# A change to a kernel

A Trainium2 kernel in raw Bass. Each change is traced through the code before it is run; then its result is given, and at the end why.

## The inputs

From the reference program:

~~~python
D_MODEL = 1024
BATCH = 1
SEQ = 256
DEPTH = 1
DEC_BATCH = 1
DEC_SEQ = 64
PAST_LEN = 128
CHUNK = 64
SSM_HEADS = 16
SSM_HEAD_DIM = 64
D_SSM = SSM_HEADS * SSM_HEAD_DIM
SSM_GROUPS = 2
D_STATE = 128
CONV_W = 4
D_CONV = D_SSM + 2 * SSM_GROUPS * D_STATE
SSD_CHUNK = CHUNK
ATT_HEADS = 8
ATT_HEAD_DIM = 64
D_ATT = ATT_HEADS * ATT_HEAD_DIM
LEFT_CHUNKS = 8
ATT_LEFT = LEFT_CHUNKS * CHUNK
BAND = ATT_LEFT + CHUNK
REL_CLIP = 128
ATT_SCALE = ATT_HEAD_DIM ** -0.5
D_MIX = D_SSM + D_ATT
D_IN_PROJ = D_SSM + D_CONV + SSM_HEADS + 3 * D_ATT
N_EXPERTS = 32
TOP_K = 4
D_FF = D_MODEL
SWIGLU_ALPHA = 1.702
SWIGLU_LIMIT = 7.0
MOE_BLOCK = 128
EPS = 1e-5
kernel_name = "hybrid_ssd_chunkattn_moe_stream_step"
_drawn_inputs = setup_inputs
def setup_inputs(seed: int = 0) -> dict:
    key = jax.random.key(seed)
    ks = jax.random.split(key, 25)
    f32 = jnp.float32
    nrm = lambda k, shape, s: jax.random.normal(k, shape, f32) * s
    att_rows = min(ATT_LEFT, PAST_LEN)
    dt0 = jnp.exp(jax.random.uniform(ks[10], (DEPTH, SSM_HEADS), f32, math.log(1e-3), math.log(1e-1)))
    return {
        'x_prompt': nrm(ks[0], (BATCH, SEQ, D_MODEL), 1.0),
        'x_sample': nrm(ks[1], (DEC_BATCH, DEC_SEQ, D_MODEL), 1.0),
        'cache_k': nrm(ks[2], (DEPTH, DEC_BATCH, att_rows, ATT_HEADS, ATT_HEAD_DIM), 1.0),
        'cache_v': nrm(ks[3], (DEPTH, DEC_BATCH, att_rows, ATT_HEADS, ATT_HEAD_DIM), 1.0),
        'state_conv': nrm(ks[4], (DEPTH, DEC_BATCH, CONV_W - 1, D_CONV), 1.0),
        'state_ssm': nrm(ks[5], (DEPTH, DEC_BATCH, SSM_HEADS, SSM_HEAD_DIM, D_STATE), 0.1),
        'norm_mix_g': 1.0 + nrm(ks[6], (DEPTH, D_MODEL), 0.02),
        'w_in': nrm(ks[7], (DEPTH, D_MODEL, D_IN_PROJ), D_MODEL ** -0.5),
        'conv_w': nrm(ks[8], (DEPTH, CONV_W, D_CONV), CONV_W ** -0.5),
        'conv_b': nrm(ks[9], (DEPTH, D_CONV), 0.02),
        'dt_bias': dt0 + jnp.log(-jnp.expm1(-dt0)),
        'a_log': jnp.log(jax.random.uniform(ks[11], (DEPTH, SSM_HEADS), f32, 1.0, 16.0)),
        'd_skip': 1.0 + nrm(ks[12], (DEPTH, SSM_HEADS), 0.1),
        'ssm_norm_g': 1.0 + nrm(ks[13], (DEPTH, D_SSM), 0.02),
        'att_norm_g': 1.0 + nrm(ks[14], (DEPTH, D_ATT), 0.02),
        'rel_bias_table': nrm(ks[15], (DEPTH, ATT_HEADS, 2 * REL_CLIP + 1), 0.1),
        'w_out': nrm(ks[16], (DEPTH, D_MIX, D_MODEL), D_MIX ** -0.5),
        'norm_ffn_g': 1.0 + nrm(ks[17], (DEPTH, D_MODEL), 0.02),
        'w_router': nrm(ks[18], (DEPTH, D_MODEL, N_EXPERTS), D_MODEL ** -0.5),
        'b_router': nrm(ks[19], (DEPTH, N_EXPERTS), 0.01),
        'w_gate_up': nrm(ks[20], (DEPTH, N_EXPERTS, D_MODEL, 2 * D_FF), D_MODEL ** -0.5),
        'b_gate_up': nrm(ks[21], (DEPTH, N_EXPERTS, 2 * D_FF), 0.02),
        'w_down': nrm(ks[22], (DEPTH, N_EXPERTS, D_FF, D_MODEL), D_FF ** -0.5),
        'b_down': nrm(ks[23], (DEPTH, N_EXPERTS, D_MODEL), 0.02),
        'norm_final_g': 1.0 + nrm(ks[24], (D_MODEL,), 0.02),
    }
def setup_inputs(seed=0):
    import zlib
    import numpy as np
    out = dict(_drawn_inputs(seed))
    spreads = {}
    factors = {'b_gate_up': 6.84, 'b_down': 7.736, 'norm_final_g': 2.837}
    for name, (base, spread) in spreads.items():
        noise = np.random.default_rng([zlib.crc32(name.encode()), seed]).standard_normal(out[name].shape)
        drawn = base * np.exp(spread * noise) if base else spread * noise
        out[name] = jnp.asarray(drawn.astype(out[name].dtype))
    for name, factor in factors.items():
        out[name] = (out[name] * factor).astype(out[name].dtype)
    return out
~~~

## The kernel

This version passes the check below. Parts that the changes do not touch are left out, as marked.

~~~python
import numpy as np
import concourse.bass as bass
from concourse import mybir
from contextlib import ExitStack
D = 1024
SP, SS = 256, 64
HEADS, P_HEAD, NSTATE, GROUPS = 16, 64, 128, 2
D_SSM = HEADS * P_HEAD
D_CONV = D_SSM + 2 * GROUPS * NSTATE
TAPS = 4
AH, AD = 8, 64
D_ATT = AH * AD
# ... lines 13 to 16 left out
NE, TOPK, F = 32, 4, 1024
# ... lines 18 to 20 left out
ROWS = [128, 128, 64]
NT = 3
# ... lines 23 to 25 left out
TC = 320
KD = D // 128
# ... lines 28 to 32 left out
CAP = 64
HALF = 512
# ... lines 35 to 43 left out
KEYS = ([128], [128, 128], [PAST, SS])
MAX_BLOCKS = NE + TC * TOPK // CAP
# ... lines 46 to 48 left out
def build(nc, x_prompt, x_sample, cache_k, cache_v, state_conv, state_ssm,
# ... lines 50 to 54 left out
    f32, i32, u32, f32r, bf16 = (mybir.dt.float32, mybir.dt.int32, mybir.dt.uint32, mybir.dt.float32r,
# ... lines 56 to 58 left out
    X = mybir.AxisListType.X
    ctx = ExitStack()
    with ctx:
        def sb(name, shape, dt=f32):
            return ctx.enter_context(nc.sbuf_tensor(name, shape, dt))
# ... lines 64 to 66 left out
        r1 = sb("r1", [128, 3072])
        r2 = sb("r2", [128, 2584])
        r3 = sb("r3", [128, 3912])
        r4 = sb("r4", [128, 3876])
# ... lines 71 to 77 stand in the diff
        gprev = sb("gprev", [128, NT])
        nbk = sb("nbk", [128, 4, NE])
        bej = sb("bej", [128, 2])
        before = sb("before", [1, NE], i32)
        blocks = sb("blocks", [1, 1], i32)
        expert_of = sb("expert_of", [1, 128], i32)
        place_of = sb("place_of", [1, 128], i32)
# ... lines 85 to 90 left out
        xb2 = sb("xb2", [128, 3, D], bf16)
        place = sb("place", [128, 128 * NT], f32r)
        sel = sb("sel", [128, CAP], bf16)
        pm = sb("pm", [128, NT, 128], bf16)
        spare = sb("spare", [128, 928])
        b_gu3 = sb("b_gu3", [128, 2 * D], bf16)
        yy2 = sb("yy2", [128, 2, HALF], f32r)
# ... lines 98 to 105 left out
        x = view(r1, 0, NT, D)
        z = view(r1, 0, NT, D)
# ... lines 108 to 112 left out
        mixS = late_slot[:, 0:8 * TC].rearrange("p (k n) -> p k n", n=TC)
        mixA = late_slot[:, 8 * TC:12 * TC].rearrange("p (k n) -> p k n", n=TC)
        s_out = (late_slot[:, 2560:3584].rearrange("p (c n) -> p c n", n=NSTATE), view(r2, 1536, 8, NSTATE))
        pad = view(r3, 0, CT, HC + 3)
        xs = view(r3, 0, NT, D)
        bt = view(r3, 3072, NT, 256)
        xn = view(r3, 0, NT, D)
        ot = xn[:, :, 0:D_ATT]
# ... lines 121 to 123 left out
        eq = r4[:, 0:NT * TOPK * NE].rearrange("p (t k e) -> p t k e", k=TOPK, e=NE)
# ... lines 125 to 128 left out
        ck = view(e2, 0, D_ATT)
        cv = view(e2, 512, D_ATT)
        ckT = view(e2, 1024, 4, PAST)
        sq = ck
# ... lines 133 to 139 stand in the diff
        pT = view(r6, 3072, 8, 128)
        scratch = view(r6, 3072, D)
        dau = view(r6, 0, 8, 128)
        ee2 = (view(r6, 1024, 8, 128), view(e3, 0, 8, 128))
        xdt2 = (view(r6, 2048, 8, P_HEAD), view(e3, 1024, 8, P_HEAD))
        xw2 = (view(r6, 2560, 8, P_HEAD), view(e3, 1536, 8, P_HEAD))
        yo = view(r6, 3072, 8, P_HEAD)
        gm = view(r6, 3584, GROUPS, 128)
        hfT = (view(r6, 0, KD, 128), view(r6, 1024, KD, 128), view(r6, 2048, KD, SS))
        squares = view(r2, 0, D)
        xe = view(r6, 0, HALF)
        xt = view(r6, 512, 4, 2, CAP)
        ug = view(r6, 1024, HALF)
        sg = view(r6, 1536, HALF)
        uu = view(r6, 2048, HALF)
        ac = view(r6, 2560, HALF)
        at = view(r6, 3072, 4, 2, CAP)
        xb = [view(r4, 384, 1536).bitcast(bf16).rearrange("p (a n) -> p a n", a=3),
              view(r4, 1920, 1536).bitcast(bf16).rearrange("p (a n) -> p a n", a=3),
              xb2]
        gates4 = view(r6, 3584, NT, 4, NE)
        b_gu = view(r5, 0, 2, D)
        b_dn = view(r5, 2048, HALF)
        xrest = view(r2, 1536, D)
        gfin = view(r2, 512, D)
        lgp = (view(r2, 1024, 128), view(r2, 1152, 128), view(r2, 1280, SS))
        chosen01 = view(r2, 1408, NE)
        ident = sb("ident", [128, 128])
        identb = sb("identb", [128, 128], bf16)
# ... lines 169 to 178 stand in the diff
        gmix, gffn, gout, cb = par[:, 0:8], par[:, 8:16], par[:, 16:28], par[:, 28:40]
        cw = par[:, 40:88].rearrange("p (j c) -> p c j", j=TAPS)
        gffn4 = sb("gffn4", [128, 2, 4])
# ... lines 182 to 192 left out
        stat = sb("stat", [128, 24])
        mx = sb("mx", [128, 4])
        sm = sb("sm", [128, 4])
        rs = sb("rs", [128, 4])
# ... lines 197 to 203 stand in the diff
        table_d = nc.dram_tensor("bias_table_clipped", (AH, 383), f32)
        names = """consts gain_in head_in late_in eps_ready par_mm par_ready cvhist_in ext_out bias_in sraw_in gfin_in ssq xnorm
            hT_mm hT_ready hist_mm hist_ev ck_mm ck_ready sraw_mm sraw_ev proj_mm proj_ev conv_done silu_done dt_mm t2_mm t2_dve
# ... lines 207 to 213 stand in the diff
            vchain achain pchain""".split()
        s = {n: sem(n) for n in names}
        x_in = [sem(f"x_in{t}") for t in range(NT)]
# ... lines 217 to 219 left out
        def bank(b, rows=128):
            return PS[0:rows, b, :]
        def bc(ap, *shape):
            return ap.to_broadcast(list(shape))
# ... lines 224 to 230 left out
        def _(sp):
# ... lines 232 to 246 left out
            sp.dma_start(x[0:SS, 2, :], x_sample[0, :, :]).then_inc(x_in[2], 16)
# ... lines 248 to 256 left out
            def load_expert(e, c):
# ... lines 258 to 261 left out
                rows = w[bass.ds(e, 1)].rearrange("a (h p k) n -> p (a h) k n", h=2, p=128)
# ... lines 263 to 267 left out
            sp.wait_ge(s["route_ready"], 1)
            used = ["gs_used", "gs_used1", "gs_used2", "gu_mm", "ds_used", "d_mm"]
            with sp.Fori(1, NE) as e:
                first = sp.value_load(before[0:1, bass.ds(e, 1)], min_val=1, max_val=MAX_BLOCKS)
# ... lines 272 to 274 left out
            for t in range(2):
                sp.wait_ge(s["fin_ready"], t + 1)
                sp.dma_start(y_prompt[0, 128 * t:128 * t + 128, :], xn[:, t, :]).then_inc(s["y_out"], 16)
            sp.wait_ge(s["fin_ready"], 3)
            sp.dma_start(y_sample[0, :, :], xn[0:SS, 2, :]).then_inc(s["y_out"], 16)
# ... lines 280 to 284 left out
        def _(pool):
            g = nc.gpsimd
            npc = [0]
            def step(ins):
# ... lines 289 to 305 stand in the diff
            step(g.tensor_copy(identb[:, :], ident[:, :]))
            step(g.tensor_tensor(row_of[:, :], ident[:, 0:NE], ident[:, 2 * NE:3 * NE], ALU.add))
            step(g.tensor_tensor(row_of[:, :], row_of[:, :], ident[:, 3 * NE:4 * NE], ALU.add))
            step(g.tensor_tensor(stack[:, :], row_of[:, :], ident[:, NE:2 * NE], ALU.add))
            step(g.memset(pad[:, :, 0:3], 0.0))
            step(g.memset(hT[:, :, 256:259], 0.0))
            g.memset(stat[:, :], 1.0).then_inc(s["consts"], 1)
# ... lines 313 to 336 left out
            def bias_rows(m, arrived):
                for part in PART_ROWS:
                    pool.dma_start(b_gu[part:part + NE, m, :], b_gate_up[0][:, D * m:D * m + D]).then_inc(arrived, 16)
# ... lines 340 to 358 left out
            for m in range(2):
                raw, parts = b_gu[:, m, :], b_gu3[:, D * m:D * m + D]
                pool.wait_ge(s["b_hi"], 2 * m + 1)
                step(g.memset(parts[NE:2 * NE], 0.0))
                for low in PART_ROWS[1:]:
                    step(g.tensor_tensor(raw[low:128], raw[low:128], parts[low:128], ALU.subtract))
                    last = g.tensor_copy(parts[low:128], raw[low:128])
                    if low < PART_ROWS[-1]:
# ... lines 367 to 383 stand in the diff
        @block.scalar
        def _(act):
            a = nc.scalar
            ac_n = [0]
            def step(ins):
                ac_n[0] += 1
                ins.then_inc(s["achain"], 1)
                act.wait_ge(s["achain"], ac_n[0])
# ... lines 392 to 402 left out
            a.activation(stat[:, 11:12], stat[:, 10:11], ACT.Sqrt)
            for t in range(NT):
                rows = ROWS[t]
                act.wait_ge(x_in[t], 16)
                step(a.activation(scratch[0:rows], x[0:rows, t, :], ACT.Square, accum_out=stat[0:rows, t:t + 1]))
                a.activation(stat[0:rows, 3 + t:4 + t], stat[0:rows, t:t + 1], ACT.Sqrt,
                             scale=1.0 / D, bias=stat[0:rows, 10:11]).then_inc(s["ssq"], 1)
# ... lines 410 to 417 left out
            def copy_rows(dst, t, cols, b, func=ACT.Copy):
                if t < 2:
                    return a.activation(dst[:, t, cols], PS[:, b, :], func)
                for q in range(2):
                    last = a.activation(dst[0:SS, t, cols.start + 256 * q:cols.start + 256 * q + 256],
# ... lines 423 to 432 left out
            step(a.activation(alog[:, :], alog[:, :], ACT.Exp))
            step(a.activation(dtt[:, :, :], dta[:, :, :], ACT.Exp, scale=-1.0))
            a.activation(dtt[:, :, :], dtt[:, :, :], ACT.Ln, bias=1.0).then_inc(s["ln_done"], 1)
            for h in range(2):
                for t in range(NT):
                    n = CT + NT * h + t
                    act.wait_ge(s["proj_mm"], n + 1)
                    copy_rows(z, t, slice(512 * h, 512 * h + 512), n % 4, ACT.Silu).then_inc(s["proj_ev"], 1)
# ... lines 441 to 447 left out
            def values_out(t):
                copy_rows(vt, t, slice(0, 512), lane()).then_inc(s["lane_ev"], 1)
            def keys_out(t):
                a.activation(kt[0:ROWS[t], t, :], PS[0:ROWS[t], lane(), :], ACT.Copy).then_inc(s["lane_ev"], 1)
            def mixed(t, k, b, at):
                return a.activation(mixS[:, k, TCOL[t]:TCOL[t] + ROWS[t]], PS[:, b, at:at + ROWS[t]], ACT.Identity,
                                    scale=gout[:, k:k + 1])
# ... lines 455 to 461 left out
            def decays(t):
                rows = ROWS[t]
                act.wait_ge(s["gt_mm"], t + 1)
                a.activation(edec[0:rows, t, 0:32], PS[0:rows, 0, 0:32], ACT.Exp)
                a.activation(edec[:, t, 32:48], PS[:, 0, 32:48], ACT.Exp).then_inc(s["ed_ready"], 1)
            def segments_exp(i):
# ... lines 468 to 471 left out
                a.activation(ee2[i % 2][0:rows, :, 0:rows], seg_ps(PS, rows), ACT.Exp).then_inc(s["seg_exp"], 1)
            def norm_ssd(t):
# ... lines 474 to 478 left out
                a.activation(ss, ss, ACT.Sqrt, scale=1.0 / 512, bias=stat[0:rows, 10:11]).then_inc(s["sqrt2"], 1)
            def norm_att(t):
# ... lines 481 to 484 left out
                a.activation(ss, ss, ACT.Sqrt, scale=1.0 / 512, bias=stat[0:rows, 10:11]).then_inc(s["sqrt5"], 1)
            def attended_out(t):
                rows = ROWS[t]
                act.wait_ge(s["att_mm"], t + 1)
                for c in range(4):
                    last = a.activation(mixA[:, c, TCOL[t]:TCOL[t] + rows], PS[:, 7, 128 * c:128 * c + rows],
                                        ACT.Identity, scale=gout[:, 8 + c:9 + c])
                last.then_inc(s["mixA_ready"], 1)
            def exponents(i):
                t, rows = i // 2, ROWS[i // 2]
                nk = (128, 256, PAST + SS)[t]
                act.wait_ge(s["mx_ready"], i + 1)
                for h in range(4):
                    last = a.activation(sc[0:rows, h, 0:nk], sc[0:rows, h, 0:nk], ACT.Exp,
# ... lines 499 to 527 left out
            for q in range(4):
                act.dma_start(bias[:, 2 * q:2 * q + 2, :], bass.AP(
# ... lines 530 to 542 left out
            for q in range(2):
                a.activation(z[0:SS, 2, 512 * q:512 * q + 512], z[0:SS, 2, 512 * q:512 * q + 512], ACT.Identity,
                             scale=stat[0:SS, 18 + q:19 + q]).then_inc(s["mixn"], 1)
            exponents(1)
            act.wait_ge(s["rows_in"], 3 * 16)
            a.activation(b_gu3[:, 0:D], b_gu[:, 0, :], ACT.Copy).then_inc(s["b_hi"], 1)
# ... lines 549 to 554 left out
            a.activation(yy2[:, 0, :], b_dn, ACT.Copy).then_inc(s["b_hi"], 1)
            a.activation(b_gu3[:, D:2 * D], b_gu[:, 1, :], ACT.Copy).then_inc(s["b_hi"], 1)
# ... lines 557 to 565 left out
            def mean_square(t):
                rows = ROWS[t]
                act.wait_ge(s["out_ev"], (12, 14, OUT_PARTS)[t])
                step(a.activation(squares[0:rows], x[0:rows, t, :], ACT.Square, accum_out=stat[0:rows, t:t + 1]))
                a.activation(stat[0:rows, 3 + t:4 + t], stat[0:rows, t:t + 1], ACT.Sqrt,
                             scale=1.0 / D, bias=stat[0:rows, 10:11]).then_inc(s["sqrt3"], 1)
            def high_parts(t):
# ... lines 573 to 580 stand in the diff
                a.activation(hfT[t][:, 4:8, :], PS[:, hf_banks(t)[1], :].rearrange("p (k n) -> p k n", k=4)[:, :, 0:rows],
                             ACT.Copy).then_inc(s["hf_act"], 1)
            mean_square(0)
# ... lines 584 to 601 stand in the diff
            a.activation(xe, bank(3), ACT.Copy).then_inc(s["xe_ev"], 1)
            act.wait_ge(s["gates_mm"], 1)
            a.activation(place[:, 0:TC], PS[:, 4, 0:TC], ACT.Copy).then_inc(s["c_ready"], 1)
            act.wait_ge(s["route_ready"], 1)
            total = act.value_load(blocks[0:1, 0:1], min_val=NE, max_val=MAX_BLOCKS)
            with act.Fori(0, total) as b:
                act.wait_ge(s["g_ready"], b + 1)
                a.activation(sg, ug, ACT.Sigmoid, scale=ALPHA).then_inc(s["sig_ready"], 1)
                act.wait_ge(s["ct_mm"], b + 1)
                act.wait_ge(s["comb_mm"], 6 * b + 6)
                a.activation(place[:, :], PS[:, 5, 0:128 * NT], ACT.Copy).then_inc(s["c_ready"], 1)
                act.wait_ge(s["xe_mm"], b + 2)
                a.activation(xe, bank(3), ACT.Copy).then_inc(s["xe_ev"], 1)
# ... lines 615 to 617 left out
                a.activation(yy2[:, 0, :], bank(2), ACT.Copy).then_inc(s["yy_ready"], 1)
            for t in range(NT):
                act.wait_ge(s["o_ev"], 6 * total + 2 * t + 4)
                step(a.activation(r6[0:ROWS[t], 0:D], x[0:ROWS[t], t, :], ACT.Square,
                                  accum_out=stat[0:ROWS[t], t:t + 1]))
                a.activation(stat[0:ROWS[t], 3 + t:4 + t], stat[0:ROWS[t], t:t + 1], ACT.Sqrt,
                             scale=1.0 / D, bias=stat[0:ROWS[t], 10:11]).then_inc(s["sqrt4"], 1)
        @block.vector
        def _(dve):
            v = nc.vector
            vc = [0]
            def step(ins):
                vc[0] += 1
                ins.then_inc(s["vchain"], 1)
                dve.wait_ge(s["vchain"], vc[0])
            dve.wait_ge(s["consts"], 1)
            v.memset(stat[:, 10:11], EPS).then_inc(s["eps_ready"], 1)
# ... lines 635 to 637 left out
            def normalised(t):
                rows = ROWS[t]
                dve.wait_ge(s["ssq"], t + 1)
                step(v.reciprocal(stat[0:rows, 6 + t:7 + t], stat[0:rows, 3 + t:4 + t]))
                v.tensor_scalar(x[0:rows, t, :], x[0:rows, t, :], stat[0:rows, 6 + t:7 + t], None, ALU.mult)\
                    .then_inc(s["xnorm"], 1)
            normalised(0)
            for i in range(6):
# ... lines 646 to 649 left out
                v.tensor_tensor(hT[:, 4 * h:4 * h + 4, HCOL[t]:HCOL[t] + rows],
                                PS[:, i, :].rearrange("p (k n) -> p k n", k=4)[:, :, 0:rows],
                                bc(gmix[:, 4 * h:4 * h + 4].unsqueeze(2), 128, 4, rows), ALU.mult)\
# ... lines 653 to 655 left out
            v.tensor_copy(ext[:, 256:383], bc(tab[:, 2 * CLIP:NREL], AH, 127)).then_inc(s["ext_out"], 1)
# ... lines 657 to 659 left out
            for c in range(CT):
                dve.wait_ge(s["proj_ev"], c + 1)
                step(v.tensor_copy(pad[:, c, 259:262], prevT[:, c, :]))
                step(v.tensor_scalar(conv[:, c, :], pad[:, c, 0:HC], cw[:, c, 0:1], cb[:, c:c + 1], ALU.mult, ALU.add))
                for j in range(1, TAPS):
                    ins = v.scalar_tensor_tensor(conv[:, c, :], pad[:, c, j:j + HC], cw[:, c, j:j + 1],
                                                 conv[:, c, :], ALU.mult, ALU.add)
# ... lines 667 to 679 left out
            for t in range(NT):
                step(v.tensor_tensor(dA[0:ROWS[t], t, :], PS[0:ROWS[t], 4, 16 * t:16 * t + 16],
                                     dtb[0:ROWS[t], :], ALU.add))
# ... lines 683 to 737 left out
            for i in range(6):
# ... lines 739 to 749 left out
                if t:
# ... lines 751 to 753 left out
                    v.tensor_tensor(hh, hh, heads(6, 128), ALU.add).then_inc(s["yb_free"], 1)
# ... lines 755 to 759 left out
                v.tensor_tensor(zh, acc[0:rows], zh, ALU.mult).then_inc(s["y_ev"], 1)
# ... lines 761 to 785 left out
            def attended(i):
                t, hg, rows = i // 2, i % 2, ROWS[i // 2]
                dve.wait_ge(s["pv_mm"], i + 1)
                v.tensor_tensor(ot[0:rows, t, 256 * hg:256 * hg + 256].rearrange("p (h b d) -> p b h d", b=2, d=AD),
                                PS[0:rows, 6, 0:256].rearrange("p (b h d) -> p b h d", b=2, d=AD),
                                bc(rs[0:rows, :].rearrange("p (b h) -> p b h", b=2).unsqueeze(3), rows, 2, 2, AD),
                                ALU.mult).then_inc(s["o_ready"], 1)
# ... lines 793 to 798 left out
            def add_ssd(n):
# ... lines 800 to 805 left out
                add_part(t, h, 7, stat[:, 12 + 3 * t + gg:13 + 3 * t + gg] if t < 2 else None)
            def add_att(n):
# ... lines 808 to 810 left out
                add_part(t, h, att_bank(n), stat[:, 14 + 3 * t:15 + 3 * t])
            def add_part(t, h, b, scale):
                if t < 2:
                    xx = x[:, t, 512 * h:512 * h + 512]
                    last = v.scalar_tensor_tensor(xx, bank(b), scale, xx, ALU.mult, ALU.add)
                else:
                    for q in range(2):
                        xx = x[0:SS, 2, 512 * h + 256 * q:512 * h + 256 * q + 256]
                        part = PS[64 * q:64 * q + SS, b, 0:256]
                        if scale is None:
                            last = v.tensor_tensor(xx, xx, part, ALU.add)
                        else:
                            last = v.scalar_tensor_tensor(xx, part, scale[64 * q:64 * q + SS], xx, ALU.mult, ALU.add)
# ... lines 824 to 833 left out
            v.reciprocal(stat[0:SS, 18:20], stat[0:SS, 18:20]).then_inc(s["rec2"], 1)
# ... lines 835 to 850 left out
            step(v.reciprocal(stat[:, 14:15], stat[:, 14:15]))
# ... lines 852 to 859 left out
            step(v.tensor_tensor(yy2[:, 1, :], b_dn, yy2[:, 0, :].bitcast(f32), ALU.subtract))
            dve.wait_ge(s["sqrt5"], 2)
            step(v.reciprocal(stat[:, 17:18], stat[:, 17:18]))
# ... lines 863 to 866 left out
            def rstd(t):
                rows = ROWS[t]
                dve.wait_ge(s["sqrt3"], t + 1)
                return v.reciprocal(stat[0:rows, 6 + t:7 + t], stat[0:rows, 3 + t:4 + t])
            def normalised_rows(t):
# ... lines 872 to 877 stand in the diff
                    dve.wait_ge(s["hf_mm"], 2 * t + h + 1)
                    last = v.tensor_copy(hfT[t][:, 4 * h:4 * h + 4, :],
                                         PS[:, hf_banks(t)[h], :].rearrange("p (k n) -> p k n", k=4)[:, :, 0:rows])
                last.then_inc(s["hf_dve"], 1)
            def partial_logits(t):
                dve.wait_ge(s["lgp_mm"], t + 1)
                v.tensor_copy(lgp[t], PS[:, lgt_bank(t), 0:ROWS[t]]).then_inc(s["pl_ready"], 1)
            def logits_max(t):
                rows = ROWS[t]
                dve.wait_ge(s["lgt_mm"], t + 1)
                step(v.scalar_tensor_tensor(lg[0:rows, t, :], PS[0:rows, lgt_bank(t), 256:256 + NE], stat[0:rows, 6 + t:7 + t],
                                            brt[0:rows, :], ALU.mult, ALU.add))
                step(v.max(m8[:, t, :], lg[:, t, :]))
            def top_four(t):
                rows = ROWS[t]
                step(v.max_index(i8[:, t, :], m8[:, t, :], lg[:, t, :]))
                step(v.tensor_copy(ix[:, t, :], i8[:, t, :]))
                step(v.tensor_tensor(eq[:, t, :, :], bc(iota[:, 0:NE].unsqueeze(1), 128, TOPK, NE),
                                     bc(ix[:, t, 0:TOPK].unsqueeze(2), 128, TOPK, NE), ALU.is_equal))
# ... lines 897 to 905 stand in the diff
            step(rstd(0))
            normalised_rows(0)
            turned(0)
# ... lines 909 to 938 stand in the diff
            positions(2, 3, PS[:, 5, 0:NE])
            def one_hots(b, e, j):
                v.tensor_copy(pcur[:, :], pg[:, bass.ds(e, 1), 0:NT].rearrange("p a n -> p (a n)"))\
                    .then_inc(s["pcur_ready"], 1)
# ... lines 943 to 949 stand in the diff
            def gathered(b):
                dve.wait_ge(s["xt_mm"], b + 1)
                v.tensor_tensor(xt, bank(3).rearrange("p (c h n) -> p c h n", c=4, h=2),
                                bc(gffn4[:, :, :].rearrange("p h c -> p c h").unsqueeze(3), 128, 4, 2, CAP),
                                ALU.mult).then_inc(s["xt_ev"], 1)
            def accumulate(n, t):
                rows = ROWS[t]
# ... lines 957 to 995 stand in the diff
            gathered(0)
            total = dve.value_load(blocks[0:1, 0:1], min_val=NE, max_val=MAX_BLOCKS)
            dve.wait_ge(s["c_ready"], 1)
            for low in (NE, 3 * NE):
                v.tensor_tensor(place[low:low + NE, 0:TC], PS[low:low + NE, 4, 0:TC],
                                place[low:low + NE, 0:TC].bitcast(f32), ALU.subtract).then_inc(s["gates_held"], 1)
            dve.wait_ge(s["gates_held"], 2)
            dve.sem_inc(s["yyl_ready"], 1)
            with dve.Fori(0, total) as b:
                e = dve.value_load(expert_of[0:1, bass.ds(b, 1)], min_val=0, max_val=NE - 1)
                e_next = dve.value_load(expert_of[0:1, bass.ds(b + 1, 1)], min_val=0, max_val=NE - 1)
                j_next = dve.value_load(place_of[0:1, bass.ds(b + 1, 1)], min_val=0, max_val=TC // CAP - 1)
# ... lines 1008 to 1010 left out
                dve.wait_ge(s["ct_mm"], b + 1)
# ... lines 1012 to 1017 left out
                v.tensor_tensor(sg, sg, ug, ALU.mult).then_inc(s["glu_ready"], 1)
# ... lines 1019 to 1022 left out
                v.scalar_tensor_tensor(ac, uu, 1.0, sg, ALU.add, ALU.mult).then_inc(s["act_ready"], 1)
                accumulate(6 * b, 2)
                dve.wait_ge(s["o_ev"], 6 * b + 8)
                v.tensor_copy(gprev[:, :], pg[:, bass.ds(e, 1), NT:2 * NT].rearrange("p a n -> p (a n)"))\
# ... lines 1027 to 1029 left out
                v.tensor_tensor(yy2[:, 1, :], bank(2), yy2[:, 0, :].bitcast(f32), ALU.subtract)\
# ... lines 1031 to 1035 left out
            for t in range(NT):
                rows = ROWS[t]
                dve.wait_ge(s["sqrt4"], t + 1)
                step(v.reciprocal(stat[0:rows, 6 + t:7 + t], stat[0:rows, 3 + t:4 + t]))
                v.scalar_tensor_tensor(xn[0:rows, t, :], x[0:rows, t, :], stat[0:rows, 6 + t:7 + t],
                                       gfin[0:rows], ALU.mult, ALU.mult).then_inc(s["fin_ready"], 1)
        @block.tensor
        def _(pe):
            mm = nc.tensor.matmul
            def tr(out, in_):
                k = in_.shape[0]
                return nc.tensor.transpose(out, in_, ident[0:k, 0:k])
# ... lines 1048 to 1072 left out
            def features(w, m):
                def emit(b):
                    for k in range(KD):
                        last = mm(PS[:, b, 0:HC], w[:, k, 128 * m:128 * m + 128], hT[:, k, :],
# ... lines 1077 to 1339 left out
            def turn_rows(t):
                rows = ROWS[t]
                pe.wait_ge(s["out_ev"], (12, 14, OUT_PARTS)[t])
                for h in range(2):
# ... lines 1344 to 1346 left out
                    last.then_inc(s["hf_mm"], 1)
            def partial_logits(t):
                pe.wait_ge(s["hf_dve"], t + 1)
                if t < 2:
                    pe.wait_ge(s["hf_act"], t + 1)
                for j in range(2):
                    for q in range(4):
                        last = mm(PS[32 * q:32 * q + NE, lgt_bank(t), 0:ROWS[t]], wr[:, 2 * q + j, :], hfT[t][:, 2 * q + j, :],
                                  start=(j == 0), stop=(j == 1))
                last.then_inc(s["lgp_mm"], 1)
            def logits(t):
                pe.wait_ge(s["pl_ready"], t + 1)
                mm(PS[0:ROWS[t], lgt_bank(t), 256:256 + NE], lgp[t], stack[:, :], start=True, stop=True).then_inc(s["lgt_mm"], 1)
# ... lines 1360 to 1382 left out
            for k in range(8):
                last = tr(PS[:, 7, 64 * k:64 * k + 64], z[0:SS, 2, 128 * k:128 * k + 128])
# ... lines 1385 to 1416 left out
            pe.wait_ge(s["out_ev"], 13)
            att_part(4)
            logits(0)
# ... lines 1420 to 1443 stand in the diff
                                      xb[t][:, part, 512 * h:512 * h + 512], start=(t == 0 and part == 0),
                                      stop=(t == NT - 1 and part == 2))
                last.then_inc(s["xe_mm"], 1)
            def turn(b):
                pe.wait_ge(s["xe_ev"], b + 1)
# ... lines 1449 to 1451 left out
            def places(b):
                for t in range(NT):
                    last = mm(PS[:, 5, 128 * t:128 * t + 128], pm[:, t, :], identb[:, :], start=True, stop=True)
                last.then_inc(s["ct_mm"], 1)
            def combine(b, t):
                if t == 0:
# ... lines 1458 to 1472 stand in the diff
                last = tr(PS[0:1, 7, 128 * c:128 * c + 128], bej[:, c:c + 1])
            last.then_inc(s["bej_mm"], 1)
            turn(0)
            places(0)
            pe.wait_ge(s["gates_ready"], 1)
            for t in range(NT):
                last = tr(PS[:, 4, TCOL[t]:TCOL[t] + ROWS[t]], gates4[0:ROWS[t], t, :, :].rearrange("p a e -> p (a e)"))
            last.then_inc(s["gates_mm"], 1)
            pe.wait_ge(s["brow_ready"], 2)
            pe.wait_ge(s["route_ready"], 1)
            total = pe.value_load(blocks[0:1, 0:1], min_val=NE, max_val=MAX_BLOCKS)
            with pe.Fori(0, total) as b:
                e = pe.value_load(expert_of[0:1, bass.ds(b, 1)], min_val=0, max_val=NE - 1)
                pe.wait_ge(s["xt_ev"], b + 1)
                pe.wait_ge(s["sel_ready"], b + 1)
                for m in range(2):
                    for h in range(2):
# ... lines 1490 to 1497 stand in the diff
                        k = 2 * c + kk
                        for h in range(2):
                            last = mm(PS[64 * h:64 * h + 64, m, :], xt[:, k % 4, k // 4, :],
                                      w[:, kk, D * m + 512 * h:D * m + 512 * h + 512],
# ... lines 1502 to 1508 left out
                    else:
# ... lines 1510 to 1512 left out
                        combine(b - 1, 2)
# ... lines 1514 to 1526 left out
                for c in range(DN_CHUNKS):
# ... lines 1528 to 1530 left out
                    for kk in range(4):
                        for h in range(2):
                            last = mm(PS[64 * h:64 * h + 64, 2, :], at[:, kk, c, :],
# ... lines 1534 to 1536 left out
            for t in range(NT):
                combine(total - 1, t)
# ... lines 1539 to 1543 left out
    return v.rearrange("p (n k) -> p n k", k=4)[:, :, c]
def lane_bank(n):
    return (7, 1)[n % 2]
def att_bank(n):
# ... lines 1548 to 1553 stand in the diff
    v = PS[0:rows, 2:4, 0:4 * rows]
    return v.rearrange("p b (h n) -> p b h n", n=rows)
_INS = ['x_prompt', 'x_sample', 'cache_k', 'cache_v', 'state_conv', 'state_ssm',
        'norm_mix_g', 'w_in', 'conv_w', 'conv_b', 'dt_bias', 'a_log', 'd_skip', 'ssm_norm_g',
        'att_norm_g', 'rel_bias_table', 'w_out', 'norm_ffn_g', 'w_router', 'b_router',
        'w_gate_up', 'b_gate_up', 'w_down', 'b_down', 'norm_final_g']
_OUTS = [(1, SP, D), (1, SS, D), (1, 1, SP, AH, AD), (1, 1, SP, AH, AD), (1, 1, TAPS - 1, D_CONV),
         (1, 1, HEADS, P_HEAD, NSTATE), (1, 1, SS, AH, AD), (1, 1, SS, AH, AD), (1, 1, TAPS - 1, D_CONV),
# ... lines 1562 to 1578 left out
~~~

## The check

Each version is built for the chip and then run in the instruction-level simulator with its race detector on. The run must end, and the outputs must be finite and agree with the reference within bounds. A version can fail by a data race, a semaphore race, a deadlock, NaN or inf, wrong values, a read of memory that it has not written, or a refusal by the build. The simulator fills memory that was never written with NaN and refuses most reads of bytes that still belong to an earlier tile.

## Change 1, to the kernel above

~~~diff
--- before.py
+++ after.py
@@ -71,7 +71,7 @@
         r5 = sb("r5", [128, 2584])
         r6 = sb("r6", [128, 4096])
         lg = sb("lg", [128, NT, NE])
-        one = sb("one", [128, NT, NE])
+        expo = sb("expo", [128, NT, NE])
         chosen = sb("chosen", [128, NT, NE])
         pg = sb("pg", [128, NE, 2 * NT])
         pcur = sb("pcur", [128, NT])
@@ -133,7 +133,7 @@
         hraw = view(r6, 0, D_CONV)
         tab = r6[0:AH, 1536:1536 + NREL]
         ext = r6[0:AH, 1800:2183]
-        iota_i = r6[:, 2200:2200 + TC].bitcast(i32)
+        iota_i = r6[:, 2200:2201 + TC].bitcast(i32)
         pidx_i = r6[:, 2199:2200].bitcast(i32)
         bias = view(r6, 0, AH, 256)
         sc = view(r6, 2048, 4, 256)
@@ -169,10 +169,10 @@
         stack = sb("stack", [128, NE])
         row_of = sb("row_of", [128, NE])
         upper = sb("upper", [128, 128])
-        strict = sb("strict", [128, 128])
         lower = sb("lower", [128, 128])
         ones = sb("ones", [128, 128])
-        iota = sb("iota", [128, TC])
+        iota = sb("iota", [128, TC + 1])
+        rank = iota[:, 1:TC + 1]
         prevT = sb("prevT", [128, CT, 3])
         cst = sb("cst", [128, CT, 6])
         par = sb("par", [128, 88])
@@ -197,7 +197,6 @@
         m8 = sb("m8", [128, NT, 8])
         i8 = sb("i8", [128, NT, 8], u32)
         ix = sb("ix", [128, NT, 8])
-        pv = sb("pv", [128, NT, 4])
         ps4 = sb("ps4", [128, NT])
         pidx = sb("pidx", [128, 1])
         PS = ctx.enter_context(nc.psum_tensor("PS", [128, 8, 512], f32))
@@ -207,7 +206,7 @@
             dtc_ready ln_done cst_ready cst_mm cso_ready cso_out ktv_out lane_mm lane_ev dau_ready seg_mm seg_exp gt_mm
             gm_ready ed_ready m_ready xw_ready y_mm y_ev yb_free hst_mm hst_ev sout_out sqrt2 rec2 mixn turn_mm mixS_ready
             qk_mm mx_ready exp_ready pT_mm pT_ready pv_mm o_ready sqrt5 att_mm mixA_ready out_mm out_ev
-            sqrt3 rstd2_ready xn_ready hf_mm hf_dve hf_act lgp_mm pl_ready lgt_mm chosen_ready chosen01_ready rexp pv_ready pos_mm route_ready p_ready xe_mm ct_mm xe_ev
+            sqrt3 rstd_ready xn_ready hf_mm hf_dve hf_act lgp_mm pl_ready lgt_mm chosen_ready chosen01_ready rexp pv_ready pos_mm route_ready p_ready xe_mm ct_mm xe_ev
             xt_mm xt_ev gu_mm gate_mm gs_used gs_used1 gs_used2 ds_used g_ready sig_ready glu_ready up_ready act_ready
             comb_mm o_ev c_ready at_mm at_ev d_mm yy_ready bej_ready bej_mm b_hi brow_ready yyl_ready sel_ready rows_in up_in
             gates_ready gates_mm hi_ready mid_ready rest_ready xb_ready pcur_ready gates_held sqrt4 fin_ready y_out
@@ -289,17 +288,15 @@
                 npc[0] += 1
                 ins.then_inc(s["pchain"], 1)
                 pool.wait_ge(s["pchain"], npc[0])
-            for m in (upper, strict, lower, ident, ones):
+            for m in (upper, lower, ident, ones):
                 step(g.memset(m[:, :], 0.0 if m is ident else 1.0))
             step(g.affine_select(out=ident[:, :], in_=ident[:, :], compare_op=ALU.not_equal, fill=1.0,
                                  base=0, pattern=[[-1, 128]], channel_multiplier=1))
             step(g.affine_select(out=upper[:, :], in_=upper[:, :], compare_op=ALU.is_ge, fill=0.0,
                                  base=0, pattern=[[1, 128]], channel_multiplier=-1))
-            step(g.affine_select(out=strict[:, :], in_=strict[:, :], compare_op=ALU.is_gt, fill=0.0,
-                                 base=0, pattern=[[1, 128]], channel_multiplier=-1))
             step(g.affine_select(out=lower[:, :], in_=lower[:, :], compare_op=ALU.is_gt, fill=0.0,
                                  base=0, pattern=[[-1, 128]], channel_multiplier=1))
-            step(g.iota(iota_i, pattern=[[1, TC]], base=0, channel_multiplier=0))
+            step(g.iota(iota_i, pattern=[[1, TC + 1]], base=0, channel_multiplier=0))
             step(g.tensor_copy(iota[:, :], iota_i))
             step(g.iota(pidx_i, pattern=[[0, 1]], base=0, channel_multiplier=1))
             step(g.tensor_copy(pidx[:, :], pidx_i))
@@ -367,17 +364,14 @@
                         step(last)
                 last.then_inc(s["brow_ready"], 1)
                 pool.wait_ge(s["brow_ready"], m + 1)
-            for t in range(2):
+            for t in (1, 2):
+                cols = slice(0, D) if t == 1 else slice(HALF, D)
                 pool.wait_ge(s["hi_ready"], t + 1)
-                if t:
-                    pool.wait_ge(s["xb_ready"], t)
-                g.tensor_tensor(xrest, xn[:, t, :], xb[t][:, 0, :], ALU.subtract).then_inc(s["rest_ready"], 1)
-                pool.wait_ge(s["rest_ready"], t + 1)
+                pool.wait_ge(s["xb_ready"], t)
+                g.tensor_tensor(xrest[:, cols], xn[:, t, cols], xb[t][:, 0, cols], ALU.subtract).then_inc(s["rest_ready"], 1)
+                pool.wait_ge(s["rest_ready"], (0, 2, 4)[t])
                 pool.wait_ge(s["mid_ready"], t + 1)
-                g.tensor_tensor(xb[t][:, 2, :], xrest, xb[t][:, 1, :], ALU.subtract).then_inc(s["xb_ready"], 1)
-            pool.wait_ge(s["rest_ready"], 3)
-            pool.wait_ge(s["mid_ready"], 3)
-            g.tensor_tensor(xb[2][:, 2, :], xrest, xb[2][:, 1, :], ALU.subtract).then_inc(s["xb_ready"], 1)
+                g.tensor_tensor(xb[t][:, 2, cols], xrest[:, cols], xb[t][:, 1, cols], ALU.subtract).then_inc(s["xb_ready"], 1)
             pool.wait_ge(s["ktv_out"], 6 * 16)
             pool.wait_ge(s["gates_held"], 1)
             pool.dma_start(gfin, norm_final_g.rearrange("(a n) -> a n", a=1).to_broadcast([128, D])).then_inc(s["gfin_in"], 16)
@@ -573,8 +567,13 @@
                 act.wait_ge(s["xn_ready"], t + 1)
                 a.activation(xb[t][:, 0, :], xn[:, t, :], ACT.Copy).then_inc(s["hi_ready"], 1)
             def middle_parts(t):
-                act.wait_ge(s["rest_ready"], t + 1)
+                act.wait_ge(s["rest_ready"], (1, 2, 4)[t])
                 a.activation(xb[t][:, 1, :], xrest, ACT.Copy).then_inc(s["mid_ready"], 1)
+            def normalised_rows(t):
+                rows = ROWS[t]
+                act.wait_ge(s["rstd_ready"], t)
+                a.activation(xn[0:rows, t, :], x[0:rows, t, :], ACT.Identity, scale=stat[0:rows, 6 + t:7 + t])\
+                    .then_inc(s["xn_ready"], 1)
             def half_turned(t):
                 rows = ROWS[t]
                 act.wait_ge(s["hf_mm"], 2 * t + 2)
@@ -584,18 +583,18 @@
             norm_att(2)
             half_turned(0)
             high_parts(0)
+            middle_parts(0)
             mean_square(1)
             half_turned(1)
-            middle_parts(0)
+            normalised_rows(1)
+            mean_square(2)
             high_parts(1)
-            mean_square(2)
-            act.wait_ge(s["rstd2_ready"], 1)
-            a.activation(xn[0:SS, 2, :], x[0:SS, 2, :], ACT.Identity, scale=stat[0:SS, 8:9]).then_inc(s["xn_ready"], 1)
+            normalised_rows(2)
             high_parts(2)
             middle_parts(1)
             middle_parts(2)
             act.wait_ge(s["rexp"], 1)
-            a.activation(pv[:, :, :], pv[:, :, :], ACT.Exp).then_inc(s["pv_ready"], 1)
+            a.activation(expo[:, :, :], expo[:, :, :], ACT.Exp).then_inc(s["pv_ready"], 1)
             for free in ("at_ev", "yy_ready"):
                 act.sem_inc(s[free], 1)
             act.wait_ge(s["xe_mm"], 1)
@@ -872,6 +871,13 @@
                 rows = ROWS[t]
                 v.tensor_scalar(xn[0:rows, t, :], x[0:rows, t, :], stat[0:rows, 6 + t:7 + t], None, ALU.mult)\
                     .then_inc(s["xn_ready"], 1)
+            def rest(t, cols):
+                dve.wait_ge(s["hi_ready"], t + 1)
+                dve.wait_ge(s["xb_ready"], t)
+                v.tensor_tensor(xrest[:, cols], xn[:, t, cols], xb[t][:, 0, cols], ALU.subtract).then_inc(s["rest_ready"], 1)
+            def low_parts(t, cols):
+                dve.wait_ge(s["mid_ready"], t + 1)
+                v.tensor_tensor(xb[t][:, 2, cols], xrest[:, cols], xb[t][:, 1, cols], ALU.subtract).then_inc(s["xb_ready"], 1)
             def turned(t):
                 rows = ROWS[t]
                 for h in range(2 if t == 2 else 1):
@@ -897,9 +903,8 @@
                 v.tensor_reduce(chosen[0:rows, t, :], eq[0:rows, t, :, :].rearrange("p k e -> p e k"), axis=X, op=ALU.add)\
                     .then_inc(s["chosen_ready"], 1)
             def positions(t0, t1, found):
-                step(v.scalar_tensor_tensor(one[:, t0:t1, :], found.rearrange("p (t e) -> p t e", e=NE), 1.0,
-                                            chosen[:, t0:t1, :], ALU.add, ALU.mult))
-                step(v.tensor_scalar(pg[:, :, t0:t1].rearrange("p e t -> p t e"), one[:, t0:t1, :], -1.0, None, ALU.add))
+                step(v.tensor_tensor(pg[:, :, t0:t1].rearrange("p e t -> p t e"), found.rearrange("p (t e) -> p t e", e=NE),
+                                     chosen[:, t0:t1, :], ALU.mult))
             dve.wait_ge(s["att_mm"], 3)
             v.tensor_tensor(mixA[:, :, TCOL[2]:TC], PS[:, 1, :].rearrange("p (k n) -> p k n", n=128)[:, :, 0:SS],
                             bc(gout[:, 8:12].unsqueeze(2), 128, 4, SS), ALU.mult).then_inc(s["mixA_ready"], 1)
@@ -909,30 +914,33 @@
             dve.wait_ge(s["sqrt5"], 3)
             step(v.reciprocal(stat[SS:128, 20:21], stat[0:SS, 20:21]))
             step(v.reciprocal(stat[0:SS, 20:21], stat[0:SS, 20:21]))
+            rest(0, slice(0, D))
             add_att(3)
+            low_parts(0, slice(0, D))
             step(v.memset(place[:, TC:128 * NT].bitcast(f32), 0.0))
+            step(v.memset(nbk[:, 3, :], 0.0))
             partial_logits(0)
             add_att(4)
+            rstd(1).then_inc(s["rstd_ready"], 1)
             logits_max(0)
             top_four(0)
             turned(1)
             add_att(5)
             partial_logits(1)
-            step(rstd(1))
-            normalised_rows(1)
             turned(2)
+            dve.wait_ge(s["rstd_ready"], 1)
             logits_max(1)
             partial_logits(2)
-            rstd(2).then_inc(s["rstd2_ready"], 1)
+            rstd(2).then_inc(s["rstd_ready"], 1)
             top_four(1)
             dve.wait_ge(s["chosen_ready"], 2)
             v.tensor_tensor(chosen01, chosen[:, 0, :], chosen[:, 1, :], ALU.add).then_inc(s["chosen01_ready"], 1)
-            dve.wait_ge(s["rstd2_ready"], 1)
+            dve.wait_ge(s["rstd_ready"], 2)
             logits_max(2)
             top_four(2)
+            v.tensor_tensor(expo[:, :, :], lg[:, :, :], bc(m8[:, :, 0:1], 128, NT, NE), ALU.subtract).then_inc(s["rexp"], 1)
             dve.wait_ge(s["chosen_ready"], 3)
-            v.tensor_tensor(pv[:, :, :], m8[:, :, 0:4], bc(m8[:, :, 0:1], 128, NT, 4), ALU.subtract)\
-                .then_inc(s["rexp"], 1)
+            rest(2, slice(0, HALF))
             dve.wait_ge(s["pos_mm"], 1)
             positions(0, 2, PS[:, 6, 0:2 * NE])
             dve.wait_ge(s["pos_mm"], 2)
@@ -943,7 +951,7 @@
                 dve.wait_ge(s["pcur_ready"], b + 1)
                 for t in range(NT):
                     v.tensor_scalar(pm[:, t, :].rearrange("p (a n) -> p a n", a=2),
-                                    bc(iota[:, bass.ds(j * CAP, CAP)].unsqueeze(1), 128, 2, CAP),
+                                    bc(rank[:, bass.ds(j * CAP, CAP)].unsqueeze(1), 128, 2, CAP),
                                     pcur[:, t:t + 1], None, ALU.is_equal).then_inc(s["p_ready"], 1)
             def selector(e):
                 v.tensor_copy(sel[:, :], bc(row_of[:, bass.ds(e, 1)], 128, CAP)).then_inc(s["sel_ready"], 1)
@@ -957,39 +965,33 @@
                 for h in range(2):
                     dve.wait_ge(s["comb_mm"], n + 2 * t + h + 1)
                     xx = x[0:rows, t, 512 * h:512 * h + 512]
-                    v.scalar_tensor_tensor(xx, PS[0:rows, 6 + h, :], gprev[0:rows, t:t + 1], xx, ALU.mult, ALU.add)\
+                    v.scalar_tensor_tensor(xx, PS[0:rows, out_banks(t)[h], :], gprev[0:rows, t:t + 1], xx, ALU.mult, ALU.add)\
                         .then_inc(s["o_ev"], 1)
             one_hots(0, 0, 0)
             selector(0)
-            dve.wait_ge(s["hi_ready"], 3)
-            dve.wait_ge(s["xb_ready"], 2)
-            v.tensor_tensor(xrest, xn[:, 2, :], xb[2][:, 0, :], ALU.subtract).then_inc(s["rest_ready"], 1)
-            count, nb, upto, t3 = PS[:, 2, 0:NE], nbk[:, 0, :], nbk[:, 1, :], nbk[:, 2, :]
-            step(v.memset(nbk[:, 3, :], 0.0))
+            low_parts(2, slice(0, HALF))
+            count, nb, upto = PS[:, 2, 0:NE], nbk[:, 0, :], nbk[:, 1, :]
             step(v.tensor_scalar(nb, count, float(CAP), 1.0, ALU.is_gt, ALU.add))
             for m in range(2, TC // CAP):
                 step(v.scalar_tensor_tensor(nb, count, float(CAP * m), nb, ALU.is_gt, ALU.add))
             step(v.tensor_tensor_scan(upto, nb, nbk[:, 3, :], 0.0, ALU.add, ALU.add))
-            step(v.tensor_scalar(t3, upto, pidx[:, 0:1], None, ALU.is_le))
-            step(v.tensor_reduce(bej[:, 0:1], t3, axis=X, op=ALU.add))
-            step(v.tensor_tensor(t3, t3, nb, ALU.mult))
-            step(v.tensor_reduce(bej[:, 1:2], t3, axis=X, op=ALU.add))
-            step(v.tensor_scalar(bej[:, 0:1], bej[:, 0:1], float(NE - 1), None, ALU.min))
+            step(v.tensor_scalar(nbk[:, 2, :], upto, pidx[:, 0:1], None, ALU.is_le))
+            step(v.tensor_tensor(nbk[:, 3, :], nbk[:, 2, :], nb, ALU.mult))
+            step(v.tensor_reduce(bej[:, :], nbk[:, 2:4, :], axis=X, op=ALU.add))
             v.tensor_tensor(bej[:, 1:2], pidx[:, :], bej[:, 1:2], ALU.subtract).then_inc(s["bej_ready"], 1)
-            step(v.tensor_tensor(t3[0:1], upto[0:1], nb[0:1], ALU.subtract))
-            step(v.tensor_copy(before[:, :], t3[0:1]))
+            step(v.tensor_tensor(nb[0:1], upto[0:1], nb[0:1], ALU.subtract))
+            step(v.tensor_copy(before[:, :], nb[0:1]))
             step(v.tensor_copy(blocks[:, :], upto[0:1, NE - 1:NE]))
             dve.wait_ge(s["pv_ready"], 1)
-            step(v.tensor_reduce(ps4[:, :], pv[:, :, :], axis=X, op=ALU.add))
+            step(v.tensor_tensor(expo[:, :, :], expo[:, :, :], chosen[:, :, :], ALU.mult))
+            step(v.tensor_reduce(ps4[:, :], expo[:, :, :], axis=X, op=ALU.add))
             step(v.reciprocal(ps4[:, :], ps4[:, :]))
-            step(v.tensor_tensor(pv[:, :, :], pv[:, :, :], bc(ps4[:, :].unsqueeze(2), 128, NT, 4), ALU.mult))
-            step(v.tensor_tensor(eq[:, :, :, :], eq[:, :, :, :], bc(pv[:, :, :].unsqueeze(3), 128, NT, TOPK, NE), ALU.mult))
-            step(v.tensor_reduce(pg[:, :, NT:2 * NT].rearrange("p e t -> p t e"),
-                                 eq[:, :, :, :].rearrange("p t k e -> p t e k"), axis=X, op=ALU.add))
-            v.tensor_copy(gates4, bc(pg[:, :, NT:2 * NT].rearrange("p e t -> p t e").unsqueeze(2), 128, NT, 4, NE))\
-                .then_inc(s["gates_ready"], 1)
+            v.tensor_tensor(gates4, bc(expo[:, :, :].unsqueeze(2), 128, NT, 4, NE),
+                            bc(ps4[:, :].unsqueeze(2).unsqueeze(3), 128, NT, 4, NE), ALU.mult).then_inc(s["gates_ready"], 1)
+            dve.wait_ge(s["gates_ready"], 1)
+            step(v.tensor_copy(pg[:, :, NT:2 * NT].rearrange("p e t -> p t e"), gates4[:, :, 0, :]))
             dve.wait_ge(s["bej_mm"], 1)
-            step(v.tensor_copy(expert_of[:, :], PS[0:1, 7, 0:128]))
+            step(v.tensor_scalar(expert_of[:, :], PS[0:1, 7, 0:128], float(NE - 1), None, ALU.min))
             v.tensor_scalar(place_of[:, :], PS[0:1, 7, 128:256], 0.0, None, ALU.max).then_inc(s["route_ready"], 1)
             dve.wait_ge(s["route_ready"], 1)
             dve.sem_inc(s["o_ev"], 2)
@@ -1420,24 +1422,26 @@
             turn_rows(1)
             att_part(5)
             partial_logits(1)
+            pe.wait_ge(s["chosen_ready"], 1)
+            mm(PS[:, 6, 0:NE], upper[:, :], chosen[:, 0, :], start=True, stop=True)
+            mm(PS[:, 6, NE:2 * NE], ones[:, :], chosen[:, 0, :], start=True, stop=False)
             turn_rows(2)
             logits(1)
             partial_logits(2)
-            pe.wait_ge(s["chosen_ready"], 1)
-            mm(PS[:, 6, 0:NE], strict[:, :], chosen[:, 0, :], start=True, stop=True)
-            mm(PS[:, 6, NE:2 * NE], ones[:, :], chosen[:, 0, :], start=True, stop=False)
             logits(2)
             pe.wait_ge(s["chosen_ready"], 2)
-            mm(PS[:, 6, NE:2 * NE], strict[:, :], chosen[:, 1, :], start=False, stop=True).then_inc(s["pos_mm"], 1)
+            mm(PS[:, 6, NE:2 * NE], upper[:, :], chosen[:, 1, :], start=False, stop=True).then_inc(s["pos_mm"], 1)
             pe.wait_ge(s["chosen01_ready"], 1)
             mm(PS[:, 5, 0:NE], ones[:, :], chosen01, start=True, stop=False)
             mm(PS[:, 2, 0:NE], ones[:, :], chosen01, start=True, stop=False)
             pe.wait_ge(s["chosen_ready"], 3)
-            mm(PS[:, 5, 0:NE], strict[0:SS, :], chosen[0:SS, 2, :], start=False, stop=True)
+            mm(PS[:, 5, 0:NE], upper[0:SS, :], chosen[0:SS, 2, :], start=False, stop=True)
             mm(PS[:, 2, 0:NE], ones[0:SS, :], chosen[0:SS, 2, :], start=False, stop=True).then_inc(s["pos_mm"], 1)
             def gather(b):
                 pe.wait_ge(s["p_ready"], 3 * b + 3)
                 for t in range(NT):
+                    if isinstance(b, int):
+                        pe.wait_ge(s["xb_ready"], (1, 2, 4)[t])
                     for part in range(3):
                         for h in range(2):
                             last = mm(PS[64 * h:64 * h + 64, 3, :], pm[:, t, 64 * h:64 * h + 64],
@@ -1458,15 +1462,15 @@
                     pe.wait_ge(s["yy_ready"], b + 2)
                     pe.wait_ge(s["yyl_ready"], b + 2)
                     pe.wait_ge(s["c_ready"], b + 2)
-                pe.wait_ge(s["o_ev"], 6 * (b + 1) + 2 * t + 2)
+                if t != 1:
+                    pe.wait_ge(s["o_ev"], 6 * (b + 1) + t + 2)
                 for part in range(2):
                     for h in range(2):
                         half = slice(64 * h, 64 * h + 64)
-                        last = mm(PS[:, 6 + h, :], place[half, 128 * t:128 * t + 128], yy2[half, part, :],
+                        last = mm(PS[:, out_banks(t)[h], :], place[half, 128 * t:128 * t + 128], yy2[half, part, :],
                                   start=(part == 0), stop=(part == 1))
                         if part:
                             last.then_inc(s["comb_mm"], 1)
-            pe.wait_ge(s["xb_ready"], NT)
             gather(0)
             pe.wait_ge(s["bej_ready"], 1)
             for c in range(2):
@@ -1490,8 +1494,9 @@
                         mm(PS[64 * h:64 * h + 64, m, :], sel[:, :], b_gu3[:, D * m + 512 * h:D * m + 512 * h + 512],
                            start=True, stop=False)
                 for c in range(GU_CHUNKS):
-                    if c in (1, 2):
-                        combine(b - 1, c - 1)
+                    if c == 1:
+                        combine(b - 1, 0)
+                        combine(b - 1, 1)
                     pe.wait_ge(w_full[EXPERT_SLOT[c]], expert_arrival(c) + 16 * e)
                     w = ring[:, EXPERT_SLOT[c], :].rearrange("p (k n) -> p k n", k=2)
                     def gate_up(kk, m):
@@ -1548,6 +1553,8 @@
     return (7, 7, 7, 0, 7, 1)[n]
 def lgt_bank(t):
     return (4, 0, 7)[t]
+def out_banks(t):
+    return ((6, 7), (2, 4), (6, 7))[t]
 def hf_banks(t):
     return ((2, 3), (5, 6), (2, 3))[t]
 def seg_ps(PS, rows):
~~~

### Trace

1. The diff, hunk by hunk.
- `one` is replaced by `expo` (same size). `iota_i` grows to r6[2200:2521]. `strict` and `pv` go. `iota` has 321 columns, with `rank = iota[:, 1:TC + 1]`.
- `rstd2_ready` becomes `rstd_ready`.
- Pool: no strict mask; the residual loop runs t=1 (all columns) and t=2 (512:1024).
- ACT: `middle_parts(0)` moves earlier, `normalised_rows(1)` and `(2)` are on ACT, Exp runs on `expo`.
- DVE: `rest` and `low_parts` for t=0 and half of t=2, new `positions`, `rank` in the one-hots, `out_banks`, a shorter `bej` chain, gates from `expo*chosen`.
- PE: `upper` for `strict`, bank 6 matmuls earlier, per-tile `xb_ready` waits, combine t=1 into banks 2 and 4.

2. Positions. `upper` keeps column minus partition >= 0, so the matmul gives an inclusive count. The old value was (exclusive+1)*chosen-1; the new one is inclusive*chosen. A chosen token in place 0 gives 1, and `rank[0]` is 1. An unchosen one gives 0, and `rank` holds no 0. At j=4 the slice is iota[257:321], inside 321 columns. The one-expert iota `iota[:, 0:NE]` still starts at 0. The numbers agree.

3. Does the earlier write to bank 6 meet ACT's read of the transposed half? `hf_banks(1)` is (5, 6), and `half_turned(1)` reads bank 6. PE first runs `partial_logits(1)`, which waits `hf_act` >= 2. The columns NE:2NE group stays open over `turn_rows(2)` (banks 2, 3), `logits(1)` (bank 0) and bank 7, so no other start flag hits bank 6. Closed by `pe.wait_ge(s["hf_act"], t + 1)`.

4. Residual semaphores. `rest_ready`: DVE t=0 gives 1; Pool t=1 waits `xb_ready` 1 and gives 2; DVE and Pool halves of t=2 both wait `xb_ready` 2 and give 3 and 4 in either order. Consumers wait 1, 2, 4. `xb_ready` is 1 (DVE), 2 (Pool), then 3 and 4; `gather(0)` waits (1, 2, 4). DVE cannot add its t=2 increment before Pool's t=1 one, since `rest(2)` waits `xb_ready` 2. No count can be met by a wrong increment. xrest is rewritten only after the prior low part raised `xb_ready`, which follows `mid_ready`, so ACT's read is covered too.

5. Can `rest(0)` hang? It waits `hi_ready` 1, from `high_parts(0)` after `half_turned(0)`, which needs `hf_mm` 2. The printed wait of `turn_rows(0)` is `out_ev` 12, reached before `add_att(3)`. ACT `middle_parts(0)` then needs only `rest_ready` 1, and DVE `low_parts(0)` follows. `mean_square(1)` needs `out_ev` 14 from `add_att(3)`, before DVE's `rstd(1)`. `normalised_rows(1)` needs `rstd_ready` 1. PE's `chosen_ready` 1 comes from `top_four(0)`, which needs nothing later from PE. No cycle in the printed lines.

6. xrest is r2[1536:2560], which is also `s_out[1]`, stored by a DMA. The first writer changes from Pool to DVE. The wait on `sout_out` is in left-out lines, so this stays undecided.

7. ACT now writes xn[1]. It waits `rstd_ready` 1; DVE's reads of the aliased area precede that on its queue. `high_parts(1)` waits `xn_ready` 2, and `logits_max(1)` waits `rstd_ready` for the same-engine statistic. The Trainium skill warns that a DVE scalar operand from the preceding instruction is read stale without a semaphore; here stepped instructions stand between `rstd(1)` and `logits_max(1)` as well. The pair is ordered.

8. Combine into banks 2 and 4. Bank 2 held the down product: `combine(b-1, 0)` waits `yy_ready` and `yyl_ready` b+1, so both readers are done. At b=0, bank 4 held the gates: ACT's copy is covered by `c_ready` 1, and DVE's two subtractions by `yyl_ready`, raised after `gates_held` 2. `o_ev` starts at 2. For b=0: t=0 waits 2, t=2 waits 4, so t=0's two reads of banks 6 and 7 are over. At b=1 these are 8 and 10, matching six increments per block. t=1 follows t=0 in queue order, whose wait covers every earlier accumulate. The next writer of bank 4 inside a block, the waits ahead of the down product into bank 2, and where DVE runs accumulate t=1, are in left-out lines.

9. The `bej` chain. nbk[2] holds the comparisons and nbk[3] their product with nb, written after the stepped scan read its zeros. The reduce over nbk[2:4] gives two columns. The clamp at 31 moves to the copy out of PSUM, before the integer store. Values are unchanged.

10. Gates on live rows. exp(lg - max)*chosen divided by its sum equals the old softmax over the four. `rexp` precedes Exp, `pv_ready` follows it, and `gates_ready` is waited before the same-engine read of gates4. Live rows are right.

11. What about partitions 64 to 127 of tile 2? `chosen` is written there by `chosen[0:rows, t, :]` for rows=64 only, yet `positions` reads all 128 rows in both versions, so an initial fill exists in left-out lines. What must it be? `gather` contracts `pm[:, t, :]` over all 128 partitions against `xb[t]`, whose padding rows come from xn[:, 2, :], r3 columns 2048:3072. The `pad` view (12*323 = 3876 columns on 128 partitions) wrote convolution inputs there, and the printed writers of xn cover rows 0:64. A nonzero `chosen` on padding rows would select such rows into an expert's place unless they were zeroed, so a fill of 0 is what the design calls for. The fill itself is unseen.

12. With that fill, the new chain on padding rows of t=2 runs: `expo*chosen` = 0 for all 32 experts; `tensor_reduce(ps4[:, :], ...)` = 0; `reciprocal(ps4[:, :], ps4[:, :])` = 1/0 = inf; gates4 = 0*inf = NaN. The old code summed four exponentials, whose first is exp(0) = 1, so its sum was at least 1 on every row.

13. Does the NaN reach an output? The gates transpose reads `gates4[0:ROWS[t], t]`, rows 0:64. The copy to `pg` takes all rows and `gprev` copies them, but accumulate reads `gprev[0:rows, t:t+1]`. The outputs stay finite. The inf and NaN do arise on the way, in DVE results, on every schedule.

14. Weighing. Semaphore counts, bank reuse and positions close in the printed lines. The riskiest unseen order is xrest against the `s_out` store. The strongest fault is the reciprocal of a zero sum in tile 2's padding rows: certain on every schedule if the fill is 0, and met before the expert loop. It fails only if the run rejects non-finite intermediate values, since outputs are untouched. The forecast is a non-finite value on the way, with a pass as the close alternative.

Verdict before the run: it produces NaN or inf (chance of passing: 46 in 100).

### Result

The version produced NaN or inf.

~~~text
NonfiniteError: ps4 has 8192 nonfinite elements, 16.666666666666664%
~~~

## Trying a fix

Step 12 found this fault. The message names `ps4`, and its 16.67% is one sixth: one of NT = 3 columns, on partitions 64 to 127 only. The repair must give those zero sums a finite reciprocal without changing live rows.

~~~diff
--- before.py
+++ after.py
@@ -986,4 +986,5 @@
             step(v.tensor_tensor(expo[:, :, :], expo[:, :, :], chosen[:, :, :], ALU.mult))
             step(v.tensor_reduce(ps4[:, :], expo[:, :, :], axis=X, op=ALU.add))
+            step(v.tensor_scalar(ps4[:, :], ps4[:, :], 0.5, None, ALU.max))
             step(v.reciprocal(ps4[:, :], ps4[:, :]))
             v.tensor_tensor(gates4, bc(expo[:, :, :].unsqueeze(2), 128, NT, 4, NE),
~~~

A live row's sum holds exp(0), about 1, so the floor of 0.5 leaves it alone. A padding row gets reciprocal 2 and gates of 0, which stay finite in `gates4`, `pg` and `gprev`. The added instruction waits on `vchain`, whose count comes from `step`, and takes no space. The remaining risk is a race the early stop hid, chiefly banks 2 and 4 inside the expert loop, where lines are left out. Chance of passing: 77 in 100.

The patched version passed the check.

The pass confirms that a positive divisor in tile 2's padding rows was enough; the patched version was not run on a chip. The patch cures the fault: the quotient is now finite, and token rows keep their sums. By step 13 no output reads those rows, so the patch changes the intermediate values and no output. It gives up no overlap and no part of the change, at the price of one more stepped vector instruction. Writing a nonzero divisor into those rows of `ps4` alone would also do.

## Why change 1 failed

The deciding rule comes from the check's message: a non-finite value in an intermediate buffer fails the run once a vector instruction reads it, even where no output does. Before the change each row summed four exponentials of `m8` minus its own maximum. The first was exp(0), so the divisor could not reach zero, whatever `chosen` held.

The trace in hindsight. The forecast was right, and steps 11 and 12 decided it. Step 13 found correctly that no output reads the padding rows.

Step 11 is false in "12*323 = 3876 columns": `pad` is `view(r3, 0, CT, HC + 3)`, which is 12*326 = 3912, the size of `r3`. The conclusion does not rest on it.

Step 11 inferred the zero fill, which stands in left-out lines. The share in the message supports it: 64 of the 384 entries of `ps4` are one sixth. The count of 8192 is larger than the whole of `ps4` but fits its broadcast read for `gates4`, 64 * 4 * 32, and the message does not name the partitions; that they are 64 to 127 of tile 2 follows from the code. Step 14's doubt, whether non-finite intermediates are rejected, is settled by the message. Step 6's question about the `s_out` store over `xrest`, and step 8's about the next writers of banks 2 and 4, rested on left-out lines. The patched version has the same order in both places and passed the simulator.

To carry over. When a softmax sum over the top values is replaced by a masked sum over all entries, check every row that the reciprocal covers, padding rows of a short tile included, for an all-zero mask.
